# A change to a kernel

A Trainium2 kernel in raw Bass. Each change is traced through the code before it is run; then its result is given, and at the end why.

## The inputs

From the reference program:

~~~python
D_MODEL = 1024
BATCH = 1
SEQ = 512
DEPTH = 1
EPS = 1e-6
NEG_INF = -1e30
FORCE_SCORE = 1e4
N_BRANCH = 3
GMLP_WIDTH = 1024
GMLP_GROUPS = 4
GMLP_GROUP_DIM = GMLP_WIDTH // GMLP_GROUPS
GMLP_CHUNK = 128
NSA_HEADS = 16
NSA_KV_GROUPS = 4
NSA_HEAD_DIM = 64
NSA_HPG = NSA_HEADS // NSA_KV_GROUPS
NSA_Q_WIDTH = NSA_HEADS * NSA_HEAD_DIM
NSA_KV_WIDTH = NSA_KV_GROUPS * NSA_HEAD_DIM
CMP_BLOCK = 32
CMP_STRIDE = 16
CMP_HIDDEN = 256
SEL_BLOCK = 64
SEL_TOP_N = 16
WINDOW = 512
NSA_Q_CHUNK = 64
RNN_WIDTH = 1024
RNN_HEADS = 16
RNN_HEAD_DIM = RNN_WIDTH // RNN_HEADS
CONV_WIDTH = 4
LRU_C = 8.0
D_FF = -(-8 * D_MODEL // (3 * 256)) * 256
IN_SPLITS = (GMLP_WIDTH, GMLP_WIDTH, NSA_Q_WIDTH, 6 * NSA_KV_WIDTH, N_BRANCH * NSA_HEADS, RNN_WIDTH, RNN_WIDTH, N_BRANCH * D_MODEL)
D_IN = sum(IN_SPLITS)
DEPTH_2 = 2
HEAD_DIM = 64
N_HEADS_A = 8
N_HEADS_B = 8
N_KV_HEADS_B = 2
DILATED_BRANCHES = ((128, 1), (512, 4), (2048, 16))
WINDOW_B = 128
REL_BUCKETS = 32
RWKV_HEAD = 64
def setup_inputs(seed=0):
    out = dict(first_inputs(seed))
    for name, value in second_inputs(seed + 1).items():
        if name != "x":
            out[name + "_2"] = value
    return out
def setup_inputs(seed=0):
    import zlib
    import numpy as np
    out = dict(_drawn_inputs(seed))
    spreads = {}
    factors = {'gmlp_ln_b': 2.707,
     'nsa_pe_k': 8.0,
     'rnn_ba': 4.947,
     'rnn_bx': 3.595,
     'attn_sink_2': 8.0,
     'rk_gn_w_2': 2.744,
     'rk_gn_b_2': 6.57,
     'rk_w1_2': 6.127,
     'rk_w2_2': 5.954}
    for name, (base, spread) in spreads.items():
        noise = np.random.default_rng([zlib.crc32(name.encode()), seed]).standard_normal(out[name].shape)
        drawn = base * np.exp(spread * noise) if base else spread * noise
        out[name] = __import__('jax').numpy.asarray(drawn.astype(out[name].dtype))
    for name, factor in factors.items():
        out[name] = (out[name] * factor).astype(out[name].dtype)
    return out
~~~

## The kernel

This version passes the check below. Parts that the changes do not touch are left out, as marked.

~~~python
import math
import numpy as np
import concourse.bass as bass
from concourse import mybir
F32 = mybir.dt.float32
F32R = mybir.dt.float32r
BF16 = mybir.dt.bfloat16
ALU = mybir.AluOpType
ACT = mybir.ActivationFunctionType
AX = mybir.AxisListType
P = 128
S = 512
# ... lines 13 to 29 left out
CH = 64
NCH = S // CH
# ... lines 32 to 91 left out
    def at(self, *event):
        if self.counting:
            return self.values.get(event)
        return self.values[event]
# ... lines 96 to 98 left out
    def wait_ge(self, mark):
        if mark is None or self.signals.counting:
            return
        sem, value = mark
        if self.met.get(sem.name, 0) < value:
            self.met[sem.name] = value
            self.e.wait_ge(sem, value)
    def up(self, name, *events, by=1):
        s = self.signals
        s.counts[name] = s.counts.get(name, 0) + by
        self.newest = (s.semaphore(name), s.counts[name])
        for event in events:
            s.values[event] = self.newest
        return self.newest[0], by
# ... lines 113 to 122 left out
def memory(nc, I, out):
    g = Core()
    g.I, g.out, g.sig = I, out, Signals(nc)
    g.at = g.sig.at
    base = -(-nc.sbuf_base // 64) * 64
    g.psum = [nc.alloc_psum_tensor(f"bank{i}", [P, 512], F32) for i in range(4)]
    g.psum_pair = nc.alloc_psum_tensor("banks4_5", [P, 1024], F32)[:, :]
    g.psum += [g.psum_pair[:, 0:512], g.psum_pair[:, 512:1024]]
    g.psum += [nc.alloc_psum_tensor(f"bank{i}", [P, 512], F32) for i in range(6, 8)]
    g.bank_of, g.bank_last, g.turn, g.rotating = {}, {}, 0, ROT
    def area(name, at, n, dtype=F32):
# ... lines 134 to 167 left out
    g.vec, at = {}, 0
# ... lines 169 to 282 left out
        at = W0 + layer * 2 * NB * S
# ... lines 284 to 288 left out
    R = Core()
    g.R = R
    a = Shelf("rwkv", W0, 3 * NB * S + 4 * S)
    R.kv = a.take(2 * NB * S).rearrange("p (a b s) -> p a b s", a=2, s=S)
    R.rT = a.take3(NB, S)
    R.kT, R.vT = R.kv[:, 0], R.kv[:, 1]
    R.hT = R.vT
    R.lw, R.la = a.take(S), a.take(S)
    R.tg = a.take3(2, S)
    W3 = W0 + a.size
    R.mixes = [pair(f"mix{j}", W3 + 2 * j * NB * S, NB * S) for j in range(2)]
    a = Shelf("rwkv_in", W3 + 4 * NB * S, 48 + 3 * S)
    R.own = a.take(48)
    R.raw = [a.take(S) for _ in range(3)]
    R.small = pair("mix_small", W3 + 4 * NB * S + a.size, 3 * S)
    R.kept = three(x_area, S)
    R.AR = [g.slots[(PIECE0["w_ro"] + (j + 1) % 3) % RING].rearrange("p (d c a t) -> p d c a t", d=2, a=2, t=CH) for j in range(3)]
    R.BR = [x_area[:, 2048 * j:2048 * (j + 1)].rearrange("p (a u t) -> p a u t", a=2, t=CH) for j in range(2)]
    a = Shelf("scan_a", SLOT0, 3 * UNIT)
    R.LK = a.take(2048).rearrange("p (a u t) -> p a u t", a=2, t=CH)
    R.X = a.take3(2 * NCH, CH)
    lows = [area(f"scan_low{j}", SLOT0 + 3 * UNIT + (SPLIT0["w_ro"] + j) % 3 * UNIT, UNIT) for j in range(3)]
    R.Y, R.XT = three(lows[0], CH), [three(q, CH) for q in lows[1:]]
    a = Shelf("scan_head", W3 + 2 * NB * S, 2 * NB * S)
    R.eye, R.centre = a.take(CH), a.take(CH)
    R.rm = a.take(S)
    R.wd = [a.take3(2, P) for _ in range(2)]
    R.halves = a.take(48)
    R.w0h, R.a0h, R.ka2, R.omka = R.halves[:, 0:16], R.halves[:, 16:32], R.halves[:, 32:40], R.halves[:, 40:48]
    R.kkh = a.take(8)
    R.kk = a.take(S)
    R.sg, R.ta, R.kd = (a.take3(2, S) for _ in range(3))
    R.e1 = a.take(1056)
    ed = [R.e1[:, 522 * d:522 * d + 522] for d in range(2)]
    R.e0 = three(R.e1[:, 0:1044], 522)[:, :, 1:521].rearrange("p d (c t) -> p d c t", t=65)[:, :, :, 0:CH]
    R.e1s = [three(ed[0][:, 2:522], 65)[:, :, 0:CH], three(ed[1][:, 0:520], 65)[:, :, 0:CH]]
    R.wcs = [a.take3(2, NCH) for _ in range(3)]
    R.BB, R.KB = (a.take3(2, S) for _ in range(2))
    a = Shelf("scan_b", W3, 2 * NB * S)
    R.LM = [a.take3(2 * NCH, CH) for _ in range(2)]
    R.G1, R.TBK = [a.take3(2 * NCH, CH) for _ in range(2)], [a.take3(4 * NCH, CH) for _ in range(2)]
    R.TB, R.TK = [q[:, 0:2 * NCH] for q in R.TBK], [q[:, 2 * NCH:4 * NCH] for q in R.TBK]
    a = Shelf("scan_c", W3 + 4 * NB * S, END - W3 - 4 * NB * S)
    R.wg = [a.take3(2, P) for _ in range(2)]
    R.lm = a.take(2 * 6 * CH).rearrange("p (d l a) -> p d l a", d=2, l=6)
    R.mM = a.take(4 * CH).rearrange("p (d a t) -> p d a t", d=2, a=2)
    assert 48 <= a.top - 16 * CH and a.top <= 48 + 3 * S
    R.TV = [a.take3(NCH, CH) for _ in range(2)]
    R.U, R.SA, R.Sb, R.Sw = (a.take3(2, CH) for _ in range(4))
    R.oS, R.sq = a.take3(2, S), a.take(S)
    R.ys = pair("rwkv_y", W0, NB * S)
    heads_at = W3 + 2 * NB * S
    R.apart = {"ro_unit0": pair("ro_unit0", heads_at + 1208 + S, UNIT), "ro_unit2": pair("ro_unit2", W3 + 4 * UNIT, UNIT),
               "ro_unit3": pair("ro_unit3", W3, UNIT)}
    R.sqs = [R.sq, R.KB[:, 1, :]]
    late_rates = area("last_gate", W0 + 3 * NB * S, 2 * S)
    R.gates = {NB - 2: R.kd, NB - 1: three(late_rates, S)}
# ... lines 346 to 353 left out
    R.t = outcome("rwkv_out", ("w_ro",), NB, "mlp1", "w_m110", rwkv_out, rwkv_gains, g.M[1].hs, stage="rwkv_out")
# ... lines 355 to 359 left out
def bank(g, pe, key, i=None):
    if i is None:
        i = g.turn % g.rotating
        g.turn += 1
    if i in g.bank_last:
        pe.wait_ge(g.at("drained", g.bank_last[i]))
    g.bank_last[i] = key
    g.bank_of[key] = i
    return g.psum[i]
def filled(g, lane, key):
    lane.wait_ge(g.at("filled", key))
    return g.psum[g.bank_of[key]]
# ... lines 372 to 393 left out
def act_unit(g, act, s):
# ... lines 395 to 401 left out
    act.e.activation(halves(g, s)[0], raw, ACT.Copy).then_inc(*act.up("act_unit_high", ("high", s)))
# ... lines 403 to 410 left out
def gemm_steps(name, kt, blocks):
    last = GROUP_END[GROUP_OF[name]]
    for nb in blocks:
# ... lines 414 to 420 left out
        yield "block", nb
        yield from late
def token_steps(name, sets):
    last = GROUP_END[GROUP_OF[name]]
    for n in range(sets):
        for k in range(1, NB, 2):
            s = SPLIT0[name] + (n * NB + k) // 2 + 3
            if k == NB - 1:
                for qt in range(QT):
                    yield "block", (n, qt)
# ... lines 431 to 435 left out
        ps = bank(g, pe, key)
# ... lines 437 to 482 left out
def out_steps(name, kt, last):
    for f in range(2 * kt):
# ... lines 485 to 487 left out
        if f == kt - 1 or (f == 2 * kt - 1 and not last):
            for q in range(QT):
                yield "block", (f // kt, q)
def seam_steps(name, kt):
    last = SPLIT0[name] + kt - 1
    apart = {kt - 6: last, kt - 4: last + 1, kt - 2: last + 2} if kt == NB else {kt - 3: last, kt + 1: last + 1, kt + 2: last + 2}
    for f in range(2 * kt - 8):
# ... lines 495 to 499 left out
        if f == kt - 1:
            for q in range(QT):
                yield "block", (0, q)
def half_of(n):
    return slice(n * 512, n * 512 + 512)
# ... lines 505 to 537 left out
def pe_half_block(g, pe, t, nb, half):
    key, s, at = (t.next, nb), SPLIT0[t.next] + nb, 2 * P * half
    ps = g.psum[g.bank_of[key]] if half else bank(g, pe, key)
# ... lines 541 to 594 left out
        ps = bank(g, pe, ("turned", t.nx, q, c))
# ... lines 596 to 678 left out
    ps = filled(g, dve, (t.last, (n, q)))
# ... lines 680 to 774 left out
def high_part(g, act, key, src, part):
    act.e.activation(part[0], src, ACT.Copy).then_inc(*act.up("act_part_high", ("part_high", key)))
# ... lines 777 to 782 left out
def drain_copy(g, lane, key, dst, src, *events, last=True):
    events = events + ((("drained", key),) if last else ())
    if lane.name == "act":
        return lane.e.activation(dst, src, ACT.Copy).then_inc(*lane.up("act_drained", *events))
# ... lines 787 to 801 left out
        ps = bank(g, pe, ("mixed", fb))
# ... lines 803 to 847 left out
def dve_front(g, dve):
# ... lines 849 to 861 left out
    dve.e.tensor_scalar(g.bdm, g.bd, 1.0 / CH, None, ALU.mult).then_inc(*dve.up("dve_consts", ("bdm",)))
# ... lines 863 to 869 left out
    sums = L.row_sums.rearrange("p (q n) -> p n q", n=2)
# ... lines 871 to 893 left out
        ps = filled(g, dve, ("mixed", fb))
# ... lines 895 to 901 left out
    L, I = g.L1, g.I
# ... lines 903 to 921 left out
    ps = bank(g, pe, "gates")
# ... lines 923 to 932 left out
    ps = bank(g, pe, "gates_t")
# ... lines 934 to 951 left out
def act_nsa_in(g, act):
    L = g.L1
    fence(g, act, "front")
    for what, i in gemm_steps("w_q", NB, range(NB)):
        if what == "unit":
            act_unit(g, act, i)
        elif turns(i) == "act":
            act.e.activation(L.qT[:, i, :], filled(g, act, ("w_q", i))[:, :], ACT.Copy, scale=0.125).then_inc(
                *act.up("act_drained", ("drained", ("w_q", i))))
    for dst, src in ((L.maskb, g.tri), (L.identb, g.ident)):
        act.e.activation(dst, src, ACT.Copy).then_inc(*act.up("act_masks", ("nsa_masks",)))
# ... lines 963 to 970 left out
    ps = filled(g, act, "gates_t")
# ... lines 972 to 994 left out
    L, I = g.L1, g.I
# ... lines 996 to 1029 left out
    ps = bank(g, pe, "kc")
# ... lines 1031 to 1041 left out
    ps = bank(g, pe, "vc")
# ... lines 1043 to 1050 left out
        ps = bank(g, pe, ("cmp", qt))
# ... lines 1052 to 1061 left out
        ps = filled(g, act, ("hid", c))
# ... lines 1063 to 1080 left out
def dve_compress(g, dve):
    L, sm = g.L1, g.L1.sm
    ps = filled(g, dve, "kc")
# ... lines 1084 to 1092 left out
        ps = filled(g, dve, ("cmp", qt))
# ... lines 1094 to 1097 left out
    for qt in range(QT):
        pc = L.Pc[:, qt]
        dve.wait_ge(g.at("cmp", qt))
        dve.e.tensor_reduce(sm[:, qt, 0, :], pc, AX.X, ALU.max).then_inc(*dve.up("dve_cmp"))
# ... lines 1102 to 1115 left out
def dve_compress_weights(g, dve, qt):
# ... lines 1117 to 1119 left out
    dve.e.tensor_reduce(sm[:, 1, :], pc, AX.X, ALU.add).then_inc(*dve.up("dve_cmp"))
# ... lines 1121 to 1134 left out
    at = 0
# ... lines 1136 to 1165 left out
def pe_nsa_scores(g, pe, n, i):
# ... lines 1167 to 1173 left out
    for qt, at in score_blocks(i):
        for ps in banks:
            end_of = at + (qt + 1) * P
            pe.e.matmul(ps[:, end_of - P:end_of], L.identb, L.maskb, start=at == 0, stop=False, skip_group_check=True)
    for qt, at in score_blocks(i):
        w = (qt + 1) * P
        if hh >= 2:
            qh, ql = (q[:, hh, qt * P:(qt + 1) * P] for q in L.qs)
            for q, k in ((qh, kh), (qh, kl), (ql, kh)):
                for par, ps in enumerate(banks):
                    rows = slice(64 * par, 64 * par + 64)
                    m = pe.e.matmul(ps[:, at:at + w], q[rows, :], k[rows, 0:w], start=False, stop=q is ql, skip_group_check=True)
            continue
        for par, ps in enumerate(banks):
            rows = slice(64 * par, 64 * par + 64)
# ... lines 1189 to 1193 left out
        ps = bank(g, pe, ("pt", n, i, par))
        for kt, at in weight_blocks(i):
# ... lines 1196 to 1205 left out
    for kt, at in weight_blocks(i):
# ... lines 1207 to 1215 left out
        ps = bank(g, pe, ("cpt", hh, par))
# ... lines 1217 to 1228 left out
def pe_nsa(g, pe):
    for qt in range(QT):
        pe.wait_ge(g.at("drained", ("w_vt", (0, qt))))
    for n, (hh, br) in enumerate(NSA_JOBS):
        o = g.psum[6 + hh % 2]
# ... lines 1234 to 1253 left out
        ps = filled(g, act, ("score", n, i, par))
        act.wait_ge(g.at("maximum", n, par, SCORE_SETS[i][-1]))
        for qt, at in score_blocks(i):
# ... lines 1257 to 1292 left out
def dve_nsa_maxima(g, dve, n, i):
    for par in range(2):
        ps = filled(g, dve, ("score", n, i, par))
        if n >= 3:
            dve.wait_ge(g.at("weights_read", n - 3))
        for qt, at in score_blocks(i):
            dve.e.tensor_reduce(g.L1.nm[:, n % 3, par, qt, 0:1], ps[:, at:at + (qt + 1) * P], AX.X, ALU.max, negate=True).then_inc(
# ... lines 1300 to 1350 left out
def pe_gates(g, pe, nb):
# ... lines 1352 to 1354 left out
    for j, w in enumerate((L.bda, L.bdx)):
        ps = bank(g, pe, ("ri", nb, j))
        for par in range(2):
            half = slice(64 * par, 64 * par + 64)
# ... lines 1359 to 1374 left out
        at = j * NB + nb
# ... lines 1376 to 1389 left out
def act_rglru(g, act):
# ... lines 1391 to 1403 left out
    for what, i in gemm_steps("w_xr", NB, range(NB)):
# ... lines 1405 to 1411 left out
        act.e.activation(L.xs[i % 2][:, 3:S + 3], filled(g, act, ("w_xr", i))[:, :], ACT.Copy).then_inc(
# ... lines 1413 to 1507 left out
    L, I = g.L1, g.I
# ... lines 1509 to 1571 left out
    ps = filled(g, dve, key)
# ... lines 1573 to 1690 left out
    ps = bank(g, pe, "vb")
# ... lines 1692 to 1699 left out
def act_attn_in(g, act):
    A = g.A
    fence(g, act, "ffn")
    for what, i in gemm_steps("w_a2", NB, range(14)):
        if what == "unit":
            act_unit(g, act, i)
        elif turns(i) == "act":
            ps = filled(g, act, ("w_a2", i))
            if i < 8:
                act.e.activation(A.qT[:, i, :], ps[:, :], ACT.Copy, scale=0.125).then_inc(
# ... lines 1710 to 1763 left out
        at = half_of(half)
        ps = filled(g, dve, ("bv", half))
# ... lines 1766 to 1768 left out
    A, I = g.A, g.I
# ... lines 1770 to 1792 left out
def pe_attn_scores(g, pe, n, i):
# ... lines 1794 to 1798 left out
    for qt, at in attn_blocks(n, i):
        a0, a1 = keys(n, qt)
        for par, ps in enumerate(banks):
            rows = slice(64 * par, 64 * par + 64)
# ... lines 1803 to 1807 left out
        ps = bank(g, pe, ("apt", n, i, par))
        for kt, at in attn_blocks(n, i):
# ... lines 1810 to 1818 left out
    for kt, at in attn_blocks(n, i):
# ... lines 1820 to 1893 left out
        for qt, at in attn_blocks(n, i):
# ... lines 1895 to 1923 left out
def dve_attn_weighted(g, dve, n, qt):
    A = g.A
    for par in range(2):
        pb = A.Pb[2 * (n % 3) + par][:, qt, slice(*keys(n, qt))]
# ... lines 1928 to 1960 left out
def pool_attn(g, pool):
    A = g.A
    for n in range(NB):
        pool.wait_ge(g.at("afactors", n))
        for par in range(2):
            pb = A.Pb[2 * (n % 3) + par][:, QT - 1, slice(*keys(n, QT - 1))]
# ... lines 1967 to 2057 left out
    return cols(g.R.mixes[WIDE[c][1]], k) if c in WIDE else cols(g.R.small, k % 3)
def mix_sum(g, c, k):
    return g.R.raw[k % 3] if c in WIDE else g.R.kept[:, k, :]
def pe_side_gemm(g, pe, name, blocks, part, ready, after=None):
    banks = [bank(g, pe, (name, nb)) for nb in blocks]
    for k in range(NB):
        for nb, ps in zip(blocks, banks):
# ... lines 2065 to 2090 left out
def act_mix_own(g, act, c, k):
    R, m = g.R, 8 * c + k
# ... lines 2093 to 2096 left out
        before = (c, k - 3) if k >= 3 else ({2: 0, 3: 2}.get(c), (6, 7, 5)[k])
# ... lines 2098 to 2103 left out
    act.e.activation(mix_sum(g, c, k), R.hT[:, k, :], ACT.Copy, scale=R.own[:, m:m + 1]).then_inc(*act.up("act_mix", ("mix_own", c, k)))
# ... lines 2105 to 2109 left out
        before = (c, k - 3) if k >= 3 else ({4: 1, 5: 4}.get(c), (6, 7, 5)[k])
# ... lines 2111 to 2114 left out
    R, m = g.R, 8 * c + k
# ... lines 2116 to 2139 left out
def act_rwkv_in(g, act, first):
    R = g.R
# ... lines 2142 to 2147 left out
    for c, (name, _) in WIDE.items():
# ... lines 2149 to 2167 left out
        for what, i in gemm_steps(name, NB, range(n)):
# ... lines 2169 to 2172 left out
            dst, f = {1: (R.lw, ACT.Tanh), 4: (R.la, ACT.Copy), 5: (R.tg[:, i, :], ACT.Sigmoid)}[small]
# ... lines 2174 to 2176 left out
    R = g.R
# ... lines 2178 to 2215 left out
def pool_rwkv_in(g, pool, first):
    R, I = g.R, g.I
# ... lines 2218 to 2220 left out
    for dst, src in ((R.eye, I["eyes"][:, 0:CH]), (R.centre, I["eyes"][:, CH:P]), (R.rm, I["starts"][0, :].partition_broadcast(P))):
# ... lines 2222 to 2233 left out
def chunks(ap):
    return ap.rearrange("p (c t) -> p c t", t=CH)
def packed(ap):
    return ap.rearrange("p (a b) -> p a b", b=CH)
def both(ap):
    return ap.unsqueeze(1).broadcast_to((P, 2, S))
def pe_heads(pe, out, left, right, start=True, stop=True, cross=0):
    for h in range(2):
        rows, to = slice(64 * h, 64 * h + 64), slice(64 * (h ^ cross), 64 * (h ^ cross) + 64)
        m = pe.e.matmul(out[to], left[rows], right[rows], start=start, stop=stop, skip_group_check=True)
    return m
def slot(d, c, h):
    return 8 * d + c // 2 * 2 + h
def by_two(ap, j):
    return ap.rearrange("p (n j) t -> p j n t", j=2)[:, j]
def pe_quarter(pe, out, left, right, frm, to, start=True, stop=True):
    rows, into = slice(64 * frm, 64 * frm + 64), slice(64 * to, 64 * to + 64)
    return pe.e.matmul(out[into], left[rows], right[rows], start=start, stop=stop, skip_group_check=True)
def block(ps, n):
    return ps[:, n * CH:(n + 1) * CH]
def pe_to_pairs(g, pe, key, left, right):
    banks = [bank(g, pe, key + (h,)) for h in range(2)]
    for u in range(2 * NCH):
        for h in range(2):
            m = pe_quarter(pe, block(banks[h], u // 2), left[:, u, :], right[:, u, :], h, u % 2)
    m.then_inc(*pe.up("pe_inverse", ("filled", key + (0,)), ("filled", key + (1,))))
def pe_to_heads(g, pe, key, left, right, cross=0):
    banks = [bank(g, pe, key + (j,)) for j in range(2)]
    for u in range(2 * NCH):
        for h in range(2):
            n = slot(u // NCH, u % NCH, h)
            m = pe_quarter(pe, block(banks[u % 2], u // 2), left[:, n, :], right(n), u % 2, h ^ cross)
    m.then_inc(*pe.up("pe_inverse", ("filled", key + (0,)), ("filled", key + (1,))))
def pe_last_turned(g, pe, key, left, right):
    banks = [bank(g, pe, key + (d,)) for d in range(2)]
    for u in range(2 * NCH):
        m = pe_heads(pe, block(banks[u // NCH], u % NCH), left[:, u, :], right[:, u, :], cross=1)
    m.then_inc(*pe.up("pe_inverse", ("filled", key + (0,)), ("filled", key + (1,))))
def pe_turned_pairs(g, pe, key, src):
    banks = [bank(g, pe, key + (j,)) for j in range(2)]
# ... lines 2274 to 2282 stand in the diff
    for b in range(-2, NB - 1):
        running = {k: stage(b + ahead) for k, (stage, ahead) in plan.items() if stage and 0 <= b + ahead < NB}
        for k in ORDER[lane.name]:
            if k in running:
                next(running[k], None)
        for rest in running.values():
            for _ in rest:
                pass
def pe_head(g, pe, b):
    R = g.R
    lw, la = R.lw, R.la
    for event in (("drained", ("w_rw", 0)), ("drained", ("w_ra", 0))):
        pe.wait_ge(g.at(*event))
    ps = bank(g, pe, ("kk2", b))
    pe.wait_ge(g.at("kk_square", b))
    pe.e.matmul(ps[:, :], g.bd, R.kk, start=True, stop=True, skip_group_check=True).then_inc(*pe.up("pe_head", ("filled", ("kk2", b))))
    yield
    pe.wait_ge(g.at("wd", b))
    for d in range(2):
        own, other = slice(64 * d, 64 * d + 64), slice(64 - 64 * d, 128 - 64 * d)
        ps = bank(g, pe, ("decay_in", b, d))
        pe.e.matmul(ps[:, :], R.wd[b % 2][own, 0, :], lw[own], start=True, stop=True, skip_group_check=True).then_inc(
            *pe.up("pe_head", ("filled", ("decay_in", b, d))))
        ps = bank(g, pe, ("rate_in", b, d))
# ... lines 2307 to 2311 left out
def act_head(g, act, b):
    R = g.R
# ... lines 2314 to 2327 left out
    act.e.activation(R.kk, R.kk, ACT.Exp, scale=-0.5).then_inc(*act.up("act_head", ("kk_inverse", b)))
    yield
    for d in range(2):
        at = slice(8 * d + b, 8 * d + b + 1)
# ... lines 2332 to 2343 left out
    act.e.activation(R.kd, R.ta, ACT.Identity, scale=R.ka2[:, b:b + 1], bias=R.omka[:, b:b + 1]).then_inc(*act.up("act_head", ("kd_factor", b)))
# ... lines 2345 to 2355 left out
    for d in range(2):
        last = R.e1s[d][:, :, 0:1] if d else R.e1s[d][:, :, CH - 1:CH]
        act.e.activation(R.wcs[b % 3][:, d, :].unsqueeze(2), last, ACT.Copy).then_inc(*act.up("act_head", ("wc", b)))
    yield
    act.e.activation(R.sg, R.sg, ACT.Exp, scale=DECAY).then_inc(*act.up("act_head", ("e2", b)))
    yield
def dve_head(g, dve, b):
    R = g.R
    kT, rT = R.kT[:, b, :], R.rT[:, b, :]
    ps = filled(g, dve, ("kk2", b))
# ... lines 2366 to 2402 left out
    for d in range(2):
        dve.e.scalar_tensor_tensor(R.AR[b % 3][:, d, :, 0, :], chunks(R.kk), -2.0, R.e0[:, d], ALU.mult, ALU.mult).then_inc(
# ... lines 2405 to 2414 left out
def pool_head(g, pool, b):
    R = g.R
# ... lines 2417 to 2420 left out
    for d in range(2):
        pool.wait_ge(g.at("e1", b, d))
        pool.e.tensor_tensor(R.AR[b % 3][:, d, :, 1, :], chunks(R.rT[:, b, :]), R.e1s[d], ALU.mult).then_inc(
            *pool.up("pool_head", ("rho", b)))
        yield
def pe_rows(g, pe, b):
    R = g.R
    for d in range(2):
# ... lines 2429 to 2431 left out
        for src, ps in zip((R.BB, R.KB), banks):
            for n in range(NCH // 2):
# ... lines 2434 to 2438 left out
    for c in range(NCH):
        for h in range(2):
            m = pe_quarter(pe, block(banks[h], c // 2), R.vT[:, b, c * CH:(c + 1) * CH], R.centre, h, c % 2)
# ... lines 2442 to 2444 left out
        ps = bank(g, pe, ("bonus", b, e))
# ... lines 2446 to 2449 left out
def act_rows(g, act, b):
    R, o = g.R, b % 2
# ... lines 2452 to 2458 left out
    for h in range(2):
        key = ("tv", b, h)
        drain_copy(g, act, key, by_two(R.TV[o], h), packed(filled(g, act, key)[:, 0:256]), key)
    yield
def dve_rows(g, dve, b):
    R = g.R
    for e in range(2):
        ps = filled(g, dve, ("bonus", b, e))
# ... lines 2467 to 2470 left out
        dve.e.tensor_tensor(dst, R.vT[:, b, :], ps[:, :], ALU.mult).then_inc(
            *dve.up("dve_middle", ("bonus", b), ("drained", ("bonus", b, e))))
        yield
def pe_middle(g, pe, b):
    R, o = g.R, b % 2
    AR, XT = R.AR[b % 3], R.XT[o]
    for d in range(2):
        pe.wait_ge(g.at("bb", b))
        pe.wait_ge(g.at("kb", b))
        pe.wait_ge(g.at("minus_kk", b))
        pe.wait_ge(g.at("rho", b))
        for q in range(2):
            banks = [bank(g, pe, ("products", b, d, q, h)) for h in range(2)]
            for e, src in enumerate((R.BB, R.KB)):
                for c in range(4 * q, 4 * q + 4):
                    right = AR[:, d, c].rearrange("p a t -> p (a t)")
                    at = (2 * e + c // 2 % 2) * P
                    for h in range(2):
                        m = pe_quarter(pe, banks[h][:, at:at + P], src[:, d, c * CH:(c + 1) * CH], right, h, c % 2)
# ... lines 2490 to 2501 stand in the diff
                pe.wait_ge(g.at("masked", b, 1, d))
                pe.wait_ge(g.at("x", b, 0, d))
            else:
                pe.wait_ge(g.at("y", b, 1, d))
            ps = bank(g, pe, (name, b, 1, d))
            for u in range(8 * d, 8 * d + 8):
                m = pe_heads(pe, ps[:, u % 8 * CH:(u % 8 + 1) * CH], left[:, u, :], right[:, u, :])
# ... lines 2509 to 2515 stand in the diff
        yield
# ... lines 2517 to 2528 stand in the diff
            pe_to_pairs(g, pe, ("x", b, level), XT, R.Y)
        else:
            pe_last_turned(g, pe, ("xt", b, level), R.Y, XT)
        yield
def act_middle(g, act, b):
    R, o = g.R, b % 2
    def whole(name, dst, d, level):
        key = (name, b, level, d)
        drain_copy(g, act, key, dst[:, 8 * d:8 * d + 8, :], packed(filled(g, act, key)[:, :]), key)
    def both(key, place):
        for j in range(2):
            k = key + (j,)
            drain_copy(g, act, k, place(j), packed(filled(g, act, k)[:, :]), k)
# ... lines 2542 to 2551 stand in the diff
        yield from both(("xt", b, level), lambda j: R.XT[o][:, 8 * j:8 * j + 8, :])
        if level == 2:
            yield from both(("g1", b), lambda j: by_two(R.G1[o], j))
def dve_middle(g, dve, b):
    R, o = g.R, b % 2
    for d in range(2):
        for q in range(2):
            if b:
                dve.wait_ge(g.at("masked", b - 1, 5, d))
                for j in range(2):
                    dve.wait_ge(g.at("filled", ("g1", b - 1, j)))
            if b >= 2:
                dve.wait_ge(g.at("advanced", b - 2))
            for h in range(2):
                key = ("products", b, d, q, h)
                u = slice(8 * d + 4 * q + h, 8 * d + 4 * q + 4, 2)
                prod = filled(g, dve, key)[:, :].rearrange("p (e n a t) -> p a e n t", e=2, n=2, a=2)
                for a, dst in ((0, R.LK), (1, R.BR[o])):
                    mask = R.mM[:, d, a, :].unsqueeze(1).unsqueeze(1).broadcast_to((P, 2, 2, CH))
                    dve.e.tensor_tensor(dst[:, :, u, :], prod[:, a], mask, ALU.mult).then_inc(
                        *dve.up("dve_middle", ("masked_products", b, d), ("drained", key)))
# ... lines 2573 to 2578 stand in the diff
            *dve.up("dve_middle", ("y", b, 1, d), ("drained", ("y", b, 1, d))))
        yield
    for level in range(2, 6):
        for j in range(2):
            key = ("y", b, level, j)
            dve.e.tensor_tensor(by_two(R.Y, j), packed(filled(g, dve, key)[:, :]), R.eye.unsqueeze(1).broadcast_to((P, NCH, CH)),
                                ALU.add).then_inc(*dve.up("dve_middle", key, ("drained", key)))
            yield
def pool_middle(g, pool, b):
    R, o = g.R, b % 2
    def masked(level, d):
        u = slice(8 * d, 8 * d + 8)
        if level >= 2:
            for j in range(2):
                pool.wait_ge(g.at("filled", ("y", b, level - 2, j)) if level > 2 else g.at("xt", b, 0, d))
        pool.e.tensor_tensor(R.LM[level % 2][:, u, :], R.LK[:, 0, u, :], R.lm[:, d, level, :].unsqueeze(1).broadcast_to((P, NCH, CH)),
                             ALU.mult).then_inc(*pool.up("pool_middle", ("masked", b, level, d)))
    for d in range(2):
        u = slice(8 * d, 8 * d + 8)
        pool.wait_ge(g.at("masked_first", b, d))
        if b:
            for j in range(2):
                pool.wait_ge(g.at("filled", ("y", b - 1, 5, j)))
        masked(0, d)
        yield
        pool.wait_ge(pool.newest)
        if b >= 2:
            pool.wait_ge(g.at("advanced", b - 2))
        pool.e.tensor_tensor(R.XT[o][:, u, :], R.LM[0][:, u, :], R.eye.unsqueeze(1).broadcast_to((P, NCH, CH)), ALU.add).then_inc(
            *pool.up("pool_middle", ("xt", b, 0, d)))
        yield
    for level in range(1, 6):
        for d in range(2):
            masked(level, d)
            yield
def pe_advance(g, pe, b):
# ... lines 2615 to 2621 stand in the diff
        if i:
            pe.wait_ge(g.at("o_added", b, i - 1))
# ... lines 2624 to 2644 stand in the diff
        for d, c, h, n in heads:
            m = pe_quarter(pe, answer[h], XT[:, 8 * d + c, :], R.U[:, d, :] if i else G1[:, 8 * d + c, :], 1 - h, c % 2,
                           start=i == 0, stop=False)
# ... lines 2648 to 2655 stand in the diff
            for d, c, h, n in heads:
                pe_quarter(pe, change[1 - c % 2], TK[:, n, :], TV[:, n % 8, :], c % 2, h, start=False, stop=False)
            for d, c, h, n in heads:
# ... lines 2659 to 2665 stand in the diff
    R, o, wc = g.R, b % 2, g.R.wcs[b % 3]
    steps = g.psum_pair.rearrange("p (k x) -> p k x", k=2)
    before, answer, change = (steps[:, :, j * CH:(j + 1) * CH] for j in range(3))
    dve.wait_ge(g.at("wc", b))
    for i in range(NCH):
        if i:
            dve.wait_ge(g.at("filled", ("as", b, i)))
            dve.e.tensor_tensor(R.U, before, R.G1[o][:, i:2 * NCH - i:2 * NCH - 1 - 2 * i, :], ALU.add).then_inc(
                *dve.up("dve_advance", ("u", b, i)))
            if i < NCH - 1:
                dve.wait_ge(g.at("state", b, i - 1))
                w = wc.rearrange("p d c -> p (d c)")[:, i:2 * NCH - i:2 * NCH - 1 - 2 * i].unsqueeze(2).broadcast_to((P, 2, CH))
                dve.e.tensor_tensor(R.Sw, R.Sb, w, ALU.mult).then_inc(*dve.up("dve_advance", ("carried", b, i)))
        yield
        dve.wait_ge(g.at("filled", ("sa", b, i)))
        dve.e.tensor_copy(R.SA, answer).then_inc(*dve.up("dve_advance", ("sa", b, i)))
        yield
        if i < NCH - 1:
# ... lines 2684 to 2686 left out
            for d in range(2):
                c = (i, NCH - 1 - i)[d]
                new = change[:, 1 - c % 2, :]
                if i:
                    dve.e.scalar_tensor_tensor(R.Sb[:, d, :], new, wc[:, d, c:c + 1], R.Sw[:, d, :], ALU.mult, ALU.add).then_inc(
                        *dve.up("dve_advance", ("state", b, i)))
                else:
                    dve.e.tensor_scalar(R.Sb[:, d, :], new, wc[:, d, c:c + 1], None, ALU.mult).then_inc(
# ... lines 2695 to 2697 left out
    ps = bank(g, pe, ("variance", b, d), i)
# ... lines 2699 to 2702 left out
    ps = bank(g, pe, ("o_gate", b, d), i)
    pe.wait_ge(g.at("wg", b))
    pe.e.matmul(ps[:, :], g.R.wg[b % 2][:, d, :], g.R.tg[:, d, :], start=True, stop=True, skip_group_check=True).then_inc(
        *pe.up("pe_tail", ("filled", ("o_gate", b, d))))
def pe_tail(g, pe, b):
    for d in range(2):
        pe_variance(g, pe, b, d)
        yield
    for d in range(2):
        pe_gate(g, pe, b, d)
    pe.mark("wg_read", b)
    yield
def y_part(g, b):
    return ("w_ro", b), g.R.rT[:, b, :], cols(g.R.ys, b)
def act_tail(g, act, b):
    R = g.R
    act.wait_ge(g.at("advanced", b))
    if b:
# ... lines 2721 to 2727 stand in the diff
            act_ro_unit(g, act, 0)
        act.wait_ge(g.at("o_copied", b))
        if d:
            act.wait_ge(g.at("o_scaled", b, 0))
        elif b:
            act.wait_ge(g.at("o_scaled", b - 1, 1))
        act.e.activation(R.sq, R.oS[:, d, :], ACT.Square).then_inc(*act.up("act_tail", ("o_square", b, d)))
        yield
        act.e.activation(R.sq, filled(g, act, ("variance", b, d))[:, :], ACT.Ln, bias=g.eps[:, 1:2]).then_inc(
            *act.up("act_tail", ("drained", ("variance", b, d))))
        yield
        act.wait_ge(act.newest)
        act.e.activation(R.sq, R.sq, ACT.Exp, scale=-0.5).then_inc(*act.up("act_tail", ("o_root", b, d)))
        yield
def dve_tail(g, dve, b):
    R = g.R
    for d in range(2):
        dve.wait_ge(g.at("o_root", b, d))
        dve.e.tensor_tensor(R.oS[:, d, :], R.oS[:, d, :], R.sq, ALU.mult).then_inc(*dve.up("dve_tail", ("o_scaled", b, d)))
# ... lines 2747 to 2750 left out
    dve.e.scalar_tensor_tensor(R.oS, R.oS, g.vec["gn_w"][:, b:b + 1], R.kv[:, :, b, :], ALU.mult, ALU.add).then_inc(
        *dve.up("dve_tail", ("o_bonus", b)))
    yield
    dve.wait_ge(g.at("o_bonus", b))
    for d in range(2):
        ps = filled(g, dve, ("o_gate", b, d))
        dve.e.scalar_tensor_tensor(R.oS[:, d, :], R.oS[:, d, :], g.vec["gn_b"][:, b:b + 1], ps[:, :], ALU.add, ALU.mult).then_inc(
            *dve.up("dve_tail", ("o_gated", b), ("drained", ("o_gate", b, d))))
        yield
def pool_tail(g, pool, b):
    R = g.R
# ... lines 2762 to 2765 left out
    pool.e.tensor_tensor(R.rT[:, b, :], R.oS[:, 0, :], R.oS[:, 1, :], ALU.add).then_inc(*pool.up("pool_tail", ("o_sum", b)))
# ... lines 2767 to 2769 left out
def pe_scan(g, pe, first):
    fence(g, pe, "rwkv_in")
    g.rotating = SCAN_ROT
    stages(pe, first_head(lambda b: pe_head(g, pe, b), first), lambda b: pe_rows(g, pe, b), lambda b: pe_middle(g, pe, b),
           lambda b: pe_advance(g, pe, b), lambda b: pe_tail(g, pe, b))
# ... lines 2775 to 2777 left out
def act_scan(g, act, first):
    fence(g, act, "rwkv_in")
    stages(act, first_head(lambda b: act_head(g, act, b), first), lambda b: act_rows(g, act, b), lambda b: act_middle(g, act, b),
           None, lambda b: act_tail(g, act, b))
    act_last(g, act)
def dve_scan_set(g, dve):
    R = g.R
# ... lines 2785 to 2790 left out
def dve_scan(g, dve, first):
# ... lines 2792 to 2794 left out
    stages(dve, first_head(lambda b: dve_head(g, dve, b), first), lambda b: dve_rows(g, dve, b), lambda b: dve_middle(g, dve, b),
           lambda b: dve_advance(g, dve, b), lambda b: dve_tail(g, dve, b))
# ... lines 2797 to 2804 left out
def pe_ro(g, pe, n, k, q, first, last):
    R, f = g.R, n * NB + k
    key, s = ("w_ro", (n, q)), SPLIT0["w_ro"] + f // 2
    ps = bank(g, pe, key, 4 * n + q) if k == first else g.psum[4 * n + q]
# ... lines 2809 to 2826 left out
def pe_last(g, pe):
    R, b = g.R, NB - 1
    advance = pe_advance(g, pe, b)
# ... lines 2830 to 2869 left out
    R, b, t = g.R, NB - 1, g.R.t
# ... lines 2871 to 2896 left out
def ro_free(unit):
    b = NB - 1
    turned = ("filled", ("xt", b, 5, 1))
    return {0: (("bb", b), ("kb", b)), 1: (turned, ("advanced", b - 1)), 2: (("advanced", b - 1),), 3: (turned,),
            4: (("unit_read", SPLIT0["w_ro"] + 1),), 5: (("advanced", b),), 6: (turned,), 7: (("unit_read", SPLIT0["w_ro"] + 2),)}[unit]
def act_ro_unit(g, act, unit):
# ... lines 2903 to 2907 left out
    act.e.activation(halves(g, s)[0], raw, ACT.Copy).then_inc(*act.up("act_unit_high", ("high", s)))
def act_gate_copy(g, act, b, d):
    key = ("o_gate", b, d)
    drain_copy(g, act, key, g.R.gates[b][:, d, :], filled(g, act, key)[:, :], ("gate_kept", b, d))
def act_roots_of(g, act, b):
    sqs = g.R.sqs
    for d in range(2):
        act.e.activation(sqs[d], filled(g, act, ("variance", b, d))[:, :], ACT.Ln, bias=g.eps[:, 1:2]).then_inc(
            *act.up("act_tail", ("drained", ("variance", b, d))))
    yield
    for d in range(2):
        act.wait_ge(g.at("drained", ("variance", b, d)))
        act.e.activation(sqs[d], sqs[d], ACT.Exp, scale=-0.5).then_inc(*act.up("act_tail", ("o_root", b, d)))
    yield
def act_last(g, act):
    R, b = g.R, NB - 2
    act.wait_ge(g.at("o_sum", b - 1))
# ... lines 2925 to 2931 stand in the diff
        act.wait_ge(g.at(*event))
    for d in range(2):
        act.e.activation(R.sqs[d], R.oS[:, d, :], ACT.Square).then_inc(*act.up("act_tail", ("o_square", b, d)))
    act.wait_ge(g.at("filled", ("bonus", b + 1, 1)))
    for d in range(2):
        act_gate_copy(g, act, b, d)
    roots = act_roots_of(g, act, b)
    next(roots)
    for d in range(2):
        act_gate_copy(g, act, b + 1, d)
    act_ro_unit(g, act, 2)
    next(roots)
    act_ro_unit(g, act, 3)
    act_ro_unit(g, act, 6)
    act.wait_ge(g.at("o_sum", b))
    high_part(g, act, *y_part(g, b))
    end(g, act, "scan")
# ... lines 2949 to 2956 stand in the diff
    act_ro_unit(g, act, 4)
    next(roots)
    act_ro_unit(g, act, 5)
    act.wait_ge(g.at("o_sum", b))
    high_part(g, act, *y_part(g, b))
    act_ro_unit(g, act, 7)
    act_unit(g, act, SPLIT0["w_m110"])
    act_unit(g, act, SPLIT0["w_m110"] + 1)
    fence(g, act, "scan")
    act_seam(g, act, R.t, [("block", (0, q)) for q in range(QT)])
    end(g, act, "rwkv_out")
def dve_last_scaled(g, dve, b, d):
    R = g.R
    dve.wait_ge(g.at("o_root", b, d))
    dve.e.tensor_tensor(R.oS[:, d, :], R.oS[:, d, :], R.sqs[d], ALU.mult).then_inc(*dve.up("dve_tail", ("o_scaled", b, d)))
def dve_last_bonus(g, dve, b):
    R = g.R
    dve.wait_ge(g.at("o_scaled", b, 1))
    dve.e.scalar_tensor_tensor(R.oS, R.oS, g.vec["gn_w"][:, b:b + 1], R.kv[:, :, b, :], ALU.mult, ALU.add).then_inc(
        *dve.up("dve_tail", ("o_bonus", b)))
def dve_last_gated(g, dve, b, d):
    R = g.R
    dve.wait_ge(g.at("o_bonus", b))
    dve.wait_ge(g.at("gate_kept", b, d))
    dve.e.scalar_tensor_tensor(R.oS[:, d, :], R.oS[:, d, :], g.vec["gn_b"][:, b:b + 1], R.gates[b][:, d, :], ALU.add, ALU.mult).then_inc(
        *dve.up("dve_tail", ("o_gated", b)))
def dve_last_sum(g, dve, b):
    R = g.R
    dve.wait_ge(g.at("o_gated", b))
    dve.e.tensor_tensor(R.rT[:, b, :], R.oS[:, 0, :], R.oS[:, 1, :], ALU.add).then_inc(*dve.up("dve_tail", ("o_sum", b)))
# ... lines 2987 to 3002 left out
    steps(1)
    dve_last_gated(g, dve, b, 0)
    steps(1)
    dve_last_gated(g, dve, b, 1)
    steps(1)
    dve_last_sum(g, dve, b)
    steps(1)
    low_unit(g, dve, s + 3)
    steps(1)
    low_part(g, dve, *y_part(g, b))
    steps(1)
    low_unit(g, dve, s + 6)
    for _ in advance:
        pass
    end(g, dve, "scan")
def dve_rwkv_out(g, dve):
# ... lines 3019 to 3026 stand in the diff
    for d in range(2):
        dve_last_scaled(g, dve, b, d)
    dve_last_bonus(g, dve, b)
    for d in range(2):
        dve_last_gated(g, dve, b, d)
    dve_last_sum(g, dve, b)
    low_part(g, dve, *y_part(g, b))
    low_unit(g, dve, s + 5)
    low_unit(g, dve, s + 7)
    fence(g, dve, "scan")
    for half in range(2):
        dve.wait_ge(g.at("x_back", half))
    dve_seam(g, dve, R.t, [("block", (0, q)) for q in range(QT)] + [("unit", s + NB), ("unit", s + NB + 1)])
    end(g, dve, "rwkv_out")
def pool_x_back(g, pool, half):
    q = slice(2 * half, 2 * half + 2)
# ... lines 3043 to 3050 left out
def pool_rwkv_out(g, pool):
    b = NB - 1
    pool.wait_ge(g.at("landed", PIECE0["w_ro"] + 2))
    for event in (("advanced", b), ("state", b, NCH - 2), ("o_gated", b - 1)):
# ... lines 3055 to 3130 left out
    R = g.R
# ... lines 3132 to 3180 left out
def program(nc, I, out):
# ... lines 3182 to 3187 left out
    with nc.Block() as block:
        block.tensor(lambda e: pe_program(g, Lane("pe", e, g.sig)))
        block.scalar(lambda e: act_program(g, Lane("act", e, g.sig)))
        block.vector(lambda e: dve_program(g, Lane("dve", e, g.sig)))
        block.gpsimd(lambda e: pool_program(g, Lane("pool", e, g.sig)))
        block.sync(lambda e: sp_program(g, Lane("sp", e, g.sig)))
# ... lines 3194 to 3206 left out
def _constants():
    c = {}
    f = np.float32
    c["ident"] = np.eye(P, dtype=f)
    i = np.arange(P)
    c["tri"] = np.where(i[None, :] <= i[:, None], 0.0, NEG).astype(f)
    c["bd"] = np.kron(np.eye(2), np.ones((64, 64))).astype(f)
# ... lines 3214 to 3223 left out
    s, t = np.arange(CH)[:, None], np.arange(CH)[None, :]
    lv = [(s // n + 1 == t // n) & (s // (2 * n) == t // (2 * n)) for n in (1,) + LEVELS]
    lv = [[np.tile(m, (2, 1)) for m in ms] for ms in (lv, [m.T for m in lv])]
    eye = np.eye(CH)
    c["eyes"] = np.tile(np.concatenate([eye, eye - 1.0 / CH], 1), (2, 1)).astype(f)
# ... lines 3229 to 3232 left out
    c["starts"] = (np.arange(S) % CH > 0).astype(f).reshape(1, -1)
    return c
def _layout(x):
# ... lines 3236 to 3264 left out
    for layer in range(2):
        for j in range(2):
            half = slice(j * MLP // 2, (j + 1) * MLP // 2)
# ... lines 3268 to 3294 left out
    I = {n: nc.dram_tensor(f"in_{n}", a.shape, mybir.dt.from_np(a.dtype), kind="ExternalInput").ap()
         for n, a in arrays.items()}
# ... lines 3297 to 3302 left out
~~~

## The check

Each version is built for the chip and then run in the instruction-level simulator with its race detector on. The run must end, and the outputs must be finite and agree with the reference within bounds. A version can fail by a data race, a semaphore race, a deadlock, NaN or inf, wrong values, a read of memory that it has not written, or a refusal by the build. The simulator fills memory that was never written with NaN and refuses most reads of bytes that still belong to an earlier tile. The race detector takes semaphore waits and drains, with what follows from them, as order. Queue order serves between TensorE's matmuls and transposes, except in the row-tile case below; on another engine it does not order a compute instruction's write after an earlier compute instruction's read, whatever the distance. It also counts as data races, when nothing orders them, two engines on one PSUM bank and 32-partition quadrant, reads included; two matmuls from different row tiles of one tiling mode into one bank and quadrant; and two Pool instructions in which different Q7 cores both read or both write the same 16 partitions, the cores being counted from each operand's start partition. A wait on an engine's compute instruction covers its earlier compute instructions. Most reads of SBUF or PSUM bytes last written under another tensor's name are refused, padding included.

## Change 1, to the kernel above

~~~diff
--- before.py
+++ after.py
@@ -2274,9 +2274,9 @@
     for n in range(NCH):
         m = pe.e.transpose(banks[n // 4][:, n % 4 * P:(n % 4 + 1) * P], src[:, 2 * n:2 * n + 2, :].rearrange("p a t -> p (a t)"), g.ident)
     m.then_inc(*pe.up("pe_inverse", ("filled", key + (0,)), ("filled", key + (1,))))
-ORDER = {"pe": "mmmaatmahramarmamratmmamhammahamrtammamamaamamatamaahmmaamaram",
-         "act": "tthtttrrmrrmthrthmmhhtmmhhtmmhmmmrmmmahhhmmhhmmmmmmm",
-         "dve": "ammmmmammamhaatamamaahmmattarrttammhahaharhaammahahahahmmatmhahhaa",
+ORDER = {"pe": "mmmaatmahraaramratmmamhammahamrtammamamaamamatamaahmmaamaram",
+         "act": "tthtttrrrrthrthmmhhtmmhhtmmhmmmrmmmahhhmmhhmmmmmmm",
+         "dve": "ammmmmammamhaatammmamaahmmattarrttammhahaharhaammahahahahmmatmhahhaa",
          "pool": "mmrmmmmmmmrtmmmttmhhmmhah"}
 def stages(lane, head, rows, middle, advance, tail):
     plan = {"a": (advance, 0), "t": (tail, -1), "h": (head, 2), "m": (middle, 1), "r": (rows, 1)}
@@ -2490,12 +2490,7 @@
             m.then_inc(*pe.up("pe_products", ("filled", ("products", b, d, q, 0)), ("filled", ("products", b, d, q, 1))))
             yield
     for d in range(2):
-        ps = bank(g, pe, ("x", b, 0, d))
         pe.wait_ge(g.at("xt", b, 0, d))
-        for c in range(NCH):
-            m = pe_heads(pe, ps[:, c * CH:(c + 1) * CH], XT[:, 8 * d + c, :], R.eye)
-        m.then_inc(*pe.up("pe_inverse", ("filled", ("x", b, 0, d))))
-        yield
     for name, left, right in (("y", R.LM[1], R.X), ("x", XT, R.Y)):
         for d in range(2):
             if name == "y":
@@ -2509,7 +2504,7 @@
             m.then_inc(*pe.up("pe_inverse", ("filled", (name, b, 1, d))))
             yield
     for level in range(2, 6):
-        for j in range(2):
+        for j in (1, 0):
             pe.wait_ge(g.at("masked", b, level, j))
             pe.wait_ge(g.at("x", b, level - 1, j))
         pe_to_heads(g, pe, ("y", b, level), R.LM[level % 2], lambda n: R.X[:, n, :])
@@ -2517,12 +2512,12 @@
         pe_turned_pairs(g, pe, ("xt", b, level - 1), R.X)
         yield
         if level == 3:
-            for j in range(2):
+            for j in (1, 0):
                 pe.wait_ge(g.at("tv", b, j))
                 pe.wait_ge(g.at("masked_products", b, j))
             pe_to_heads(g, pe, ("g1", b), R.LK[:, 1], lambda n: R.TV[o][:, n % 8, :], cross=1)
             yield
-        for j in range(2):
+        for j in (1, 0):
             pe.wait_ge(g.at("y", b, level, j))
             pe.wait_ge(g.at("xt", b, level - 1, j))
         if level < 5:
@@ -2542,10 +2537,9 @@
             yield
     if b >= 2:
         act.wait_ge(g.at("advanced", b - 2))
-    for level in range(2):
-        for d in range(2):
-            whole("x", R.X, d, level)
-            yield
+    for d in range(2):
+        whole("x", R.X, d, 1)
+        yield
     for level in range(1, 6):
         if 1 < level < 5:
             yield from both(("x", b, level), lambda j: by_two(R.X, j))
@@ -2573,6 +2567,11 @@
                     if a == 0:
                         dve.mark("masked_first", b, d)
                 yield
+    for d in range(2):
+        u = slice(8 * d, 8 * d + 8)
+        dve.wait_ge(g.at("xt", b, 0, d))
+        dve.e.transpose(R.X[:, u, :], R.XT[o][:, u, :]).then_inc(*dve.up("dve_middle", ("x", b, 0, d)))
+        yield
     for d in range(2):
         ps = packed(filled(g, dve, ("y", b, 1, d))[:, :])
         dve.e.tensor_tensor(R.Y[:, 8 * d:8 * d + 8, :], ps, R.eye.unsqueeze(1).broadcast_to((P, NCH, CH)), ALU.add).then_inc(
@@ -2615,7 +2614,12 @@
     R, o = g.R, b % 2
     AR, BR, XT, G1, TB, TK, TV = R.AR[b % 3], R.BR[o], R.XT[o], R.G1[o], R.TB[o], R.TK[o], R.TV[o]
     before, answer, change = ([g.psum[4 + k][:, j * CH:(j + 1) * CH] for k in range(2)] for j in range(3))
-    O = [g.psum[6 + d] for d in range(2)]
+    def O(d, c):
+        return g.psum[6 + c // 4][:, (4 * d + c % 4) * CH:(4 * d + c % 4 + 1) * CH]
+    def pe_of_values(c, h):
+        n, frm, to = slot(0, c, h), slice(64 * (c % 2), 64 * (c % 2) + 64), slice(64 * h, 64 * h + 64)
+        out = g.psum[6 + c // 4][to].rearrange("p (d n t) -> p d n t", d=2, n=4)[:, :, c % 4]
+        pe.e.matmul(out, TV[frm, n, :], BR[frm, 1, n::8, :], start=i == 0, stop=False, skip_group_check=True)
     for i in range(NCH):
         at = [(d, (i, NCH - 1 - i)[d]) for d in range(2)]
         heads = [(d, c, h, slot(d, c, h)) for d, c in at for h in range(2)]
@@ -2624,21 +2628,21 @@
             pe.wait_ge(g.at("state", b, i - 1))
             (d, c), (e, f) = at
             pe_heads(pe, before[d], AR[:, d, c, 0, :], R.Sb[:, d, :], stop=False, cross=1)
-            pe_heads(pe, block(O[e], f), R.Sb[:, e, :], AR[:, e, f, 1, :], stop=False)
+            pe_heads(pe, O(e, f), R.Sb[:, e, :], AR[:, e, f, 1, :], start=False, stop=False)
             pe_heads(pe, before[e], AR[:, e, f, 0, :], R.Sb[:, e, :], stop=False, cross=1).then_inc(
                 *pe.up("pe_advance", ("filled", ("as", b, i))))
-            pe_heads(pe, block(O[d], c), R.Sb[:, d, :], AR[:, d, c, 1, :], stop=False).then_inc(*pe.up("pe_advance", ("o_begun", b, i)))
+            pe_heads(pe, O(d, c), R.Sb[:, d, :], AR[:, d, c, 1, :], start=False, stop=False).then_inc(*pe.up("pe_advance", ("o_begun", b, i)))
         elif b:
             pe.wait_ge(g.at("o_copied", b - 1))
         yield
         if i:
             pe.wait_ge(g.at("u", b, i))
         else:
-            for j in range(2):
+            for j in (1, 0):
                 pe.wait_ge(g.at("g1", b, j))
                 pe.wait_ge(g.at("xt", b, 5, j))
                 pe.wait_ge(g.at("tv", b, j))
-            for d in range(2):
+            for d in (1, 0):
                 pe.wait_ge(g.at("tbk", b, d, 0))
                 pe.wait_ge(g.at("tbk", b, d, 1))
                 pe.wait_ge(g.at("masked_products", b, d))
@@ -2648,8 +2652,9 @@
         m.then_inc(*pe.up("pe_advance", ("filled", ("sa", b, i))))
         if i:
             pe.wait_ge(g.at("o_begun", b, i))
-        for d, c, h, n in heads:
-            pe_quarter(pe, block(O[d], c), TV[:, n % 8, :], BR[:, 1, n, :], c % 2, h, start=i == 0, stop=False)
+        if i < NCH // 2:
+            for c, h in ((i, 0), (i, 1), (NCH - 1 - i, 0), (NCH - 1 - i, 1)):
+                pe_of_values(c, h)
         yield
         pe.wait_ge(g.at("sa", b, i))
         if i < NCH - 1:
@@ -2659,7 +2664,7 @@
                 m = pe_quarter(pe, change[1 - c % 2], TB[:, n, :], R.SA[:, h, :], c % 2, h, start=False)
             m.then_inc(*pe.up("pe_advance", ("filled", ("ds", b, i))))
         for d, c, h, n in heads:
-            m = pe_quarter(pe, block(O[d], c), R.SA[:, h, :], BR[:, 0, n, :], c % 2, h, start=False)
+            m = pe_quarter(pe, O(d, c), R.SA[:, h, :], BR[:, 0, n, :], c % 2, h, start=False)
         m.then_inc(*pe.up("pe_advance", ("advanced", b), ("o_added", b, i)))
         yield
 def dve_advance(g, dve, b):
@@ -2721,7 +2726,7 @@
         act.wait_ge(g.at("o_sum", b - 1))
         high_part(g, act, *y_part(g, b - 1))
     for d in range(2):
-        act.e.activation(R.oS[:, d, :], g.psum[6 + d][:, :], ACT.Copy).then_inc(*act.up("act_tail", ("o_copied", b)))
+        act.e.activation(R.oS[:, :, d * S // 2:(d + 1) * S // 2], g.psum[6 + d].rearrange("p (d t) -> p d t", d=2), ACT.Copy).then_inc(*act.up("act_tail", ("o_copied", b)))
         yield
     for d in range(2):
         if d and b == NB - 3:
@@ -2925,7 +2930,7 @@
     high_part(g, act, *y_part(g, b - 1))
     act.wait_ge(g.at("advanced", b))
     for d in range(2):
-        act.e.activation(R.oS[:, d, :], g.psum[6 + d][:, :], ACT.Copy).then_inc(*act.up("act_tail", ("o_copied", b)))
+        act.e.activation(R.oS[:, :, d * S // 2:(d + 1) * S // 2], g.psum[6 + d].rearrange("p (d t) -> p d t", d=2), ACT.Copy).then_inc(*act.up("act_tail", ("o_copied", b)))
     act_ro_unit(g, act, 1)
     act.wait_ge(g.at("o_copied", b))
     for event in (("o_scaled", b - 1, 1), ("filled", ("products", b + 1, 1, 1, 1)), ("tokens", b + 1)):
@@ -2949,8 +2954,9 @@
 def act_rwkv_out(g, act):
     R, b = g.R, NB - 1
     act.wait_ge(g.at("advanced", b))
-    act.e.activation(R.oS[:, 0, :], g.psum[6][:, :], ACT.Copy).then_inc(*act.up("act_tail", ("o_copied", b, 0)))
+    act.e.activation(R.oS[:, :, 0:S // 2], g.psum[6].rearrange("p (d t) -> p d t", d=2), ACT.Copy).then_inc(*act.up("act_tail", ("o_copied", b, 0)))
     act.wait_ge(act.newest)
+    act.wait_ge(g.at("o_copied", b, 1))
     act.e.activation(R.sqs[0], R.oS[:, 0, :], ACT.Square).then_inc(*act.up("act_tail", ("o_square", b, 0)))
     roots = act_roots_of(g, act, b)
     next(roots)
@@ -3019,8 +3025,9 @@
     R, b, s = g.R, NB - 1, SPLIT0["w_ro"]
     dve.wait_ge(g.at("advanced", b))
     dve.wait_ge(g.at("o_sum", b - 1))
-    dve.e.tensor_copy(R.oS[:, 1, :], g.psum[7][:, :]).then_inc(*dve.up("dve_tail", ("o_copied", b, 1)))
+    dve.e.tensor_copy(R.oS[:, :, S // 2:S], g.psum[7].rearrange("p (d t) -> p d t", d=2)).then_inc(*dve.up("dve_tail", ("o_copied", b, 1)))
     dve.wait_ge(dve.newest)
+    dve.wait_ge(g.at("o_copied", b, 0))
     dve.wait_ge(g.at("o_scaled", b - 1, 1))
     dve.e.tensor_tensor(R.sqs[1], R.oS[:, 1, :], R.oS[:, 1, :], ALU.mult).then_inc(*dve.up("dve_tail", ("o_square", b, 1)))
     low_unit(g, dve, s + 4)
~~~

### Trace

1. Hunks in order.
   - ORDER: PE loses two `m`, ACT loses two `m`, DVE gains two `m`.
   - `pe_middle`: the level-0 PE product `("x", b, 0, d)` and its rotating bank go; the `xt` waits stay.
   - Three PE wait loops run as (1, 0).
   - `act_middle`: the level-0 copy into `R.X` goes.
   - `dve_middle`: two DVE transposes from `R.XT[o]` to `R.X` are added.
   - `pe_advance`: banks 6 and 7 are split by chunk half instead of direction; the value matmuls cover both directions and run only for i < 4; state matmuls into O get `start=False`.
   - `act_tail`, `act_last`, `act_rwkv_out`, `dve_rwkv_out`: the copies to `R.oS` take half of the tokens for both directions; the last two gain a cross-wait.

2. Is the DVE transpose the same function as the removed matmul? The old one gave, per head and slot, XT.T of a 64×64 block. The Trainium skill's VectorE page says DVE transposes only independent 32×32 blocks, so a full 64×64 block would come out wrong. At level 0, however, XT is `LM[0]` plus `R.eye`, and `LM[0]` is masked by `(s // n + 1 == t // n) & (s // (2 * n) == t // (2 * n))` with n = 1, or its transpose. Nonzeros sit inside 2×2 diagonal cells, hence inside the two diagonal 32×32 blocks. The off-diagonal blocks are zero and remain zero. Values agree.

3. Operand shapes: `R.X[:, u, :]` and `R.XT[o][:, u, :]` are [128, 8, 64], contiguous 512 columns in SBUF, both multiples of 32 and both starting at partition 0. `area` defaults to F32. The Trainium skill does not say whether a 4-byte 3-D operand is taken; that remains a small build risk.

4. Who still reads `R.X` when DVE writes it? Block b-1's last PE readers are y level 5 and, after it, `pe_turned_pairs(..., ("xt", b, level - 1), R.X)`. Pool's wait on `("filled", ("y", b - 1, 5, j))` does not cover the second. But DVE has already passed `filled(g, dve, ("products", b, d, q, h))`, and `stages` drains middle b-1 on PE before middle b begins, so that fill covers both reads. ACT's level-4 write to X was awaited by PE before y level 5, so it is ordered too.

5. Readers of the new X: y level 1 waits `g.at("x", b, 0, d)`, now marked by the DVE transpose. ACT's next write, `whole("x", R.X, d, 1)`, waits for x level 1, which PE issues after both y products. DVE's read of XT precedes ACT's level-1 XT write through the same chain. XT itself is awaited by `dve.wait_ge(g.at("xt", b, 0, d))`.

6. Could the queue orders form a cycle? DVE masks yield inside `for h`, eight times, so the transposes are the ninth and tenth `m`, placed right after the eighth in "tammma". They need pool's xt for d = 0 and 1, which need `masked_first`, marked at the latest by that eighth `m`. PE formerly awaited the same xt marks earlier in its own string, so pool can supply them there. PE's y(1,0) sits at its fifth `m`; DVE's y(1,0) is the eleventh `m`, after both transposes. PE's x(1,0) then follows DVE's y(1,0). The relative order of the y steps against the `a` letters is kept.

7. Removing two rotating allocations makes each later bank wait refer to the same or an earlier key, which cannot tighten a wait. The exact yields in the omitted advance and rows lines are not printed. ACT's first two `m` were precisely the removed copies, so its string still aligns.

8. O accumulation, i = 0: `for c, h in ((i, 0), (i, 1), (NCH - 1 - i, 0), (NCH - 1 - i, 1))` gives c = 0 into bank 6 and c = 7 into bank 7, h selecting partitions 0–63 or 64–127. `start=i == 0` clears each bank × quadrant exactly once. Per the Trainium skill's PSUM page, later matmuls without the flag overwrite clear bits and add to set ones.
   - i = 1: state writes O(1,6) and O(0,1) overwrite; values for c = 1 and 6 add to those columns and overwrite O(1,1) and O(0,6).
   - i = 3: c = 3 and 4; all sixteen blocks now hold values.
   - i = 4: O(0,4) is in bank 7 and O(1,3) in bank 6; state and SA add.
   - i = 7: O(0,7) and O(1,0) finish. No term is lost or doubled.

9. Operands: `BR[frm, 1, n::8, :]` with n = 2(c//2) + h picks slots n and n + 8, the two directions, [64, 2, 64]; out is [64, 2, 64], 128 columns in one bank. The closure sees the current `i`. Both directions of BR are needed already at i = 0, and `masked_products` is awaited for d = 1 and 0 there.

10. Row tiles: at step i < 4 bank 6 receives values and SA with row tile i%2, bank 7 with (7-i)%2, one per bank. State matmuls use row tile h into h's own quadrants. `o_begun` stands between state and values, and `o_added` of i-1 between steps. For i ≥ 4 each bank again receives one SA row tile. At b > 0 the first write waits `o_copied` of b-1, whose mark is the second copy.

11. Copies: bank 6 holds c 0–3 as (d, 256), going to `oS[:, :, 0:256]`; bank 7 goes to 256–511. Order matches. `act_tail` squares after `o_copied`, covering both halves. In the last block ACT now writes part of oS[1] too; it passed `o_sum` of NB-2 in `act_last`, so earlier readers are finished. Both engines issue their copy before waiting on the other's, so there is no cycle, and each uses its own bank. DVE's later scaling of oS[1] waits `o_root`, which follows its square through the variance.

12. `g.psum[6 + d].rearrange` is called on a tensor handle without `[:, :]`; the language allows `tensor.rearrange`, so it builds.

13. Weighing: no step found a race, cycle or lost term. The riskiest new access is the DVE write of `R.X`, closed by the products fill, with its block-limited transpose made correct by the level-0 mask. What remains is builder acceptance of the transpose operands. The forecast is a pass.

Verdict before the run: it passes the check (chance of passing: 83 in 100).

### Result

The version passed the check.

## Why change 1 passed

A near version failed with a data race:

~~~text
PsumBankConflict: PSUM bank conflict (core 0): PE WRITE(bank6) and the earlier PE WRITE(bank6) both use PSUM bank 6, partitions 0-31, and nothing orders them: the earlier instruction is PE instruction #9445 and engine PE is only synchronized with PE instructions through #9408. PSUM collision: two Tensor Engine matmuls from different row tiles (stationary operands at SBUF partitions 0 and 64, tiling mode 64x64) write the same PSUM bank quadrant (partitions 0-63 and 0-63) without ordering. The PE array runs different row tiles of one tiling mode concurrently; on trn2 this is NRT error 1004 (PSUM_COLLISION) at 4 or more fp32 columns per matmul and silently wrong sums at 1-2 columns.
[cut]
~~~

From that version to this one:

~~~diff
--- before.py
+++ after.py
@@ -2620,5 +2620,5 @@
         n, frm, to = slot(0, c, h), slice(64 * (c % 2), 64 * (c % 2) + 64), slice(64 * h, 64 * h + 64)
         out = g.psum[6 + c // 4][to].rearrange("p (d n t) -> p d n t", d=2, n=4)[:, :, c % 4]
-        pe.e.matmul(out, TV[frm, n, :], BR[frm, 1, n::8, :], start=True, stop=False, skip_group_check=True)
+        pe.e.matmul(out, TV[frm, n, :], BR[frm, 1, n::8, :], start=i == 0, stop=False, skip_group_check=True)
     for i in range(NCH):
         at = [(d, (i, NCH - 1 - i)[d]) for d in range(2)]
@@ -2653,6 +2653,6 @@
         if i:
             pe.wait_ge(g.at("o_begun", b, i))
-        for j in ((0, 1), (2,), (3,))[i] if i < 3 else ():
-            for c, h in ((j, 0), (j, 1), (NCH - 1 - j, 0), (NCH - 1 - j, 1)):
+        if i < NCH // 2:
+            for c, h in ((i, 0), (i, 1), (NCH - 1 - i, 0), (NCH - 1 - i, 1)):
                 pe_of_values(c, h)
         yield
~~~

The easiest place to break is the value matmuls, which now write both directions of four chunks into each bank. In `pe_of_values`, chunk c takes its stationary rows from `64 * (c % 2)`, so neighbouring chunks are different row tiles aimed at the same partitions `64 * h`.

The near version's `((0, 1), (2,), (3,))[i]` issued chunks 0 and 1 both at i = 0. Both go to bank 6, from rows 0 and 64, with no wait between. The message names bank 6, those rows and partitions 0-63. The pair is likely `(0, 0)` and `(1, 0)`. The rule comes from the message; the PSUM page of the Trainium skill agrees.

Here `if i < NCH // 2:` with `((i, 0), (i, 1), (NCH - 1 - i, 0), (NCH - 1 - i, 1))` gives each bank one chunk per step. The SA matmuls of that step use the same row tile. `o_begun` separates the state matmuls from the values, and `o_added` separates the steps.

The flag matters too: the near version's `start=True` on chunk 1 would clear the bits chunk 0 had set in that bank and quadrants, so chunk 0's SA product would overwrite its values. The message shows only the bank conflict, not this loss. `start=i == 0`, with one chunk per bank at i = 0, clears each bank and quadrant once.

On a chip. No chip run of this version is shown, and a pass in the simulator leaves that open.

The trace in hindsight. The forecast was right. Steps 8 and 10 decided it: one clear per bank and quadrant, one row tile per bank and quadrant between waits.

Step 6 is false in "placed right after the eighth in "tammma"". The eighth `m` stands in `ammamh`; the five letters `haata` come between it and the ninth. Step 1 counts three reversed PE wait loops; the diff reverses five, three in `pe_middle` and two in `pe_advance`.

Step 6's freedom from a cycle rested partly on left-out yields, and step 3 left the transpose operands' acceptance open. The result settles both for the build and simulator, along with the bare `.rearrange` of step 12.

To carry over. When PSUM columns are regrouped so that several chunks share a bank, list per bank and quadrant which stationary row half each matmul uses between two waits, and count the `start` clears there.
